# A change to a kernel

A Trainium2 kernel in raw Bass. Each change is traced through the code before it is run; then its result is given, and at the end why.

## The inputs

From the reference program:

~~~python
D_MODEL = 1024
BATCH = 1
SEQ = 256
DEPTH = 1
MEM_LEN = 256
EPS = 1e-5
NEG = -1e30
RET_HEADS = 4
RET_DK = 64
RET_DV = 128
RET_CHUNK = 128
MOBA_HEADS = 8
MOBA_HD = 64
MOBA_BLOCK = 256
MOBA_TOPK = 3
MOBA_QCHUNK = 32
MEM_HEADS = 4
MEM_HD = 128
N_BRANCH = 3
N_EXPERTS = 32
TOP_K = 4
D_FF = D_MODEL
SWIGLU_LIMIT = 7.0
SWIGLU_ALPHA = 1.702
MOE_BLOCK = 256
RET_Q = RET_HEADS * RET_DK
RET_V = RET_HEADS * RET_DV
MOBA_W = MOBA_HEADS * MOBA_HD
MEM_W = MEM_HEADS * MEM_HD
IN_SPLITS = (RET_Q, RET_Q, RET_V, RET_V, MOBA_W, MOBA_W, MOBA_W, MEM_W, N_BRANCH * D_MODEL)
D_IN = sum(IN_SPLITS)
SPLIT_POINTS = tuple(int(v) for v in np.cumsum(IN_SPLITS)[:-1])
kernel_name = "hybrid_retention_moba_memory_moe"
_drawn_inputs = setup_inputs
def setup_inputs(seed: int = 0) -> dict:
    key = jax.random.key(seed)
    ks = jax.random.split(key, 24)
    f32 = jnp.float32
    def nrm(k, shape, fan_in):
        return jax.random.normal(k, shape, f32) * (fan_in ** -0.5)
    def gain(k, shape):
        return 1.0 + 0.02 * jax.random.normal(k, shape, f32)
    L = DEPTH
    return {
        "x": jax.random.normal(ks[0], (BATCH, SEQ, D_MODEL), f32),
        "mem": jax.random.normal(ks[1], (BATCH, MEM_LEN, D_MODEL), f32),
        "g_mix": gain(ks[2], (L, D_MODEL)),
        "w_in": nrm(ks[3], (L, D_MODEL, D_IN), D_MODEL),
        "b_gate": 0.01 * jax.random.normal(ks[4], (L, N_BRANCH * D_MODEL), f32),
        "g_ret_out": gain(ks[5], (L, RET_DV)),
        "g_moba_q": gain(ks[6], (L, MOBA_HD)),
        "g_moba_k": gain(ks[7], (L, MOBA_HD)),
        "g_mem": gain(ks[8], (L, D_MODEL)),
        "w_mem_kv": nrm(ks[9], (L, D_MODEL, 2 * MEM_W), D_MODEL),
        "g_mem_q": gain(ks[10], (L, MEM_HD)),
        "g_mem_k": gain(ks[11], (L, MEM_HD)),
        "w_br_ret": nrm(ks[12], (L, RET_V, D_MODEL), RET_V),
        "w_br_moba": nrm(ks[13], (L, MOBA_W, D_MODEL), MOBA_W),
        "w_br_mem": nrm(ks[14], (L, MEM_W, D_MODEL), MEM_W),
        "w_out": nrm(ks[15], (L, D_MODEL, D_MODEL), D_MODEL),
        "g_ffn": gain(ks[16], (L, D_MODEL)),
        "w_router": nrm(ks[17], (L, D_MODEL, N_EXPERTS), D_MODEL),
        "b_router": 0.01 * jax.random.normal(ks[18], (L, N_EXPERTS), f32),
        "w_mlp1": nrm(ks[19], (L, N_EXPERTS, D_MODEL, 2 * D_FF), D_MODEL),
        "b_mlp1": 0.01 * jax.random.normal(ks[20], (L, N_EXPERTS, 2 * D_FF), f32),
        "w_mlp2": nrm(ks[21], (L, N_EXPERTS, D_FF, D_MODEL), D_FF),
        "b_mlp2": 0.01 * jax.random.normal(ks[22], (L, N_EXPERTS, D_MODEL), f32),
    }
def setup_inputs(seed=0):
    import zlib
    import numpy as np
    out = dict(_drawn_inputs(seed))
    spreads = {}
    factors = {'b_gate': 3.87,
     'g_moba_q': 11.473,
     'g_moba_k': 2.851,
     'g_mem': 4.56,
     'g_mem_q': 2.995,
     'g_mem_k': 2.812,
     'b_mlp1': 21.599,
     'b_mlp2': 24.789,
     'g_ret_out': 5.028,
     'b_router': 3.814,
     'g_ffn': 2.829}
    for name, (base, spread) in spreads.items():
        noise = np.random.default_rng([zlib.crc32(name.encode()), seed]).standard_normal(out[name].shape)
        drawn = base * np.exp(spread * noise) if base else spread * noise
        out[name] = __import__('jax').numpy.asarray(drawn.astype(out[name].dtype))
    for name, factor in factors.items():
        out[name] = (out[name] * factor).astype(out[name].dtype)
    return out
~~~

## The kernel

This version passes the check below. Parts that the changes do not touch are left out, as marked.

~~~python
import concourse.bass as bass
from concourse import mybir
from contextlib import ExitStack
F32 = mybir.dt.float32
F32R = mybir.dt.float32r
I32 = mybir.dt.int32
U32 = mybir.dt.uint32
ALU = mybir.AluOpType
ACT = mybir.ActivationFunctionType
AX = mybir.AxisListType
P = 128
S = 256
TT = S // P
D = 1024
KC = D // P
EPS = 1e-5
RET_H, RET_DK, RET_DV = 4, 64, 128
MOBA_H, MOBA_HD = 8, 64
MEM_H, MEM_HD = 4, 128
NE = 32
# ... lines 21 to 23 left out
SL = 64
# ... lines 25 to 38 left out
MIX_RING = 4
# ... lines 40 to 43 left out
SPLIT_UNITS = [m for m, (g, _) in enumerate(UNITS) if GROUPS[g][0] not in NATIVE_GROUPS]
# ... lines 45 to 54 left out
LOADS = [("up", 0, u) for u in range(W1U)]
# ... lines 56 to 95 left out
def schedule():
# ... lines 97 to 99 left out
    def tasks(*keys):
        return [("task",) + key for key in keys]
    tiles = range(TT)
# ... lines 103 to 109 left out
    steps = []
# ... lines 111 to 115 left out
    for s, g in enumerate(SLOTS):
# ... lines 117 to 121 left out
        done = [out_block(a) for a in (2 * s - 4, 2 * s - 3) if 0 <= a < MOBA_H]
# ... lines 123 to 135 left out
        if g == "gate5":
            steps += tasks(*[("oT", "ret", t) for t in tiles])
    rest = SPLIT_UNITS[SPLIT_3 + 2:]
    for i, (n, br) in enumerate(BRANCH_ORDER):
        branch = [("split", rest.pop(0)), ("group", f"br_{br}{n}")]
        steps += branch[::-1] if i in (3, 5) else branch
        if i == 4:
            steps += tasks(*[("yT", 0, t) for t in tiles])
# ... lines 144 to 162 stand in the diff
RI = {n: i + 1 for i, n in enumerate(ROUTE)}
STEPS = schedule()
TASKS = {s[1:]: n for n, s in enumerate([s for s in STEPS if s[0] == "task"])}
N_TASKS = len(TASKS)
def host_constants():
# ... lines 168 to 172 left out
    for h in range(RET_H):
        lg = np.log1p(-np.exp2(-5.0 - h))
# ... lines 175 to 195 left out
def build(nc, a, out):
    ctx = ExitStack()
    with ctx:
        def sem(name):
            return ctx.enter_context(nc.semaphore(name))
        def sb(name, shape, dt=F32, scope=ctx):
            return scope.enter_context(nc.sbuf_tensor(name, shape, dt))
# ... lines 203 to 219 left out
        rest = [sb(f"rest{i}", [P, 2048], F32R, scope=first) for i in range(MIX_RING)]
# ... lines 221 to 268 left out
        XG = sb("XG", [P, KC, SL])
        R = sb("R", [P, 512])
# ... lines 271 to 275 left out
        SG = sb("SG", [P, TT, SL])
# ... lines 277 to 279 left out
        oh = sb("oh", [P, TT, 4, NE])
        MG = sb("MG", [P, TT, NE])
        lg = sb("lg", [P, TT, NE])
# ... lines 283 to 289 left out
        X = sb("X", [P, TT, D])
# ... lines 291 to 295 left out
        ident, before, ones, slotn = (misc[:, i * P:(i + 1) * P] for i in range(4))
        iota32 = misc[:, 4 * P:4 * P + 32]
# ... lines 298 to 302 left out
        brt = sb("brt", [P, NE])
# ... lines 304 to 307 left out
        rowgain = gains[:, 3 * KC + 5:].rearrange("p (h c o) -> p h c o", h=2, o=1)
        stat = sb("stat", [P, 3, 16 * len(NORMS)])
# ... lines 310 to 312 left out
        spare = sb("spare", [1, 4])
        v8 = sb("v8", [P, TT, 8])
# ... lines 315 to 320 stand in the diff
        parts_lg = ohw[:, :, :, :].rearrange("p t k e -> p (t k e)")
        SS = parts_lg.rearrange("p (t s) -> p t s", t=TT)
# ... lines 323 to 327 left out
        posm, G = posi[:, :, 0:NE], gi[:, :, 0:NE]
# ... lines 329 to 336 left out
        xT = hx[:, :, :].rearrange("p t (k s) -> p (t k) s", s=S)
# ... lines 338 to 345 left out
        PS = ctx.enter_context(nc.psum_tensor("PS", [P, 4096], F32))
        banks = [PS[:, i * 512:(i + 1) * 512] for i in range(8)]
        pair = [PS[:, i * 1024:(i + 1) * 1024].rearrange("p (t n) -> p t n", t=TT) for i in range(2)]
        def bank(key):
            return banks[4 + TASKS[key] % 4]
        raw_in = [sem(f"raw_in{i}") for i in range(MIX_RING)]
        ring_in = [sem(f"ring_in{i}") for i in range(SLOTS_N)]
        half_used, half_in = sem("half_used"), [sem(f"half_in{i}") for i in range(len(HALVES))]
# ... lines 354 to 359 stand in the diff
        first_w, second_w = [sem(f"first_w{i}") for i in range(3)], [sem(f"second_w{i}") for i in range(2)]
        memT_in = sem("memT_in")
# ... lines 362 to 365 left out
        task_done = sem("task_done")
        pair_free = [sem(f"pair_free{i}") for i in range(2)]
        bank_read = [sem(f"bank_read{i}") for i in range(4)]
# ... lines 369 to 379 left out
        row0_done, logits_done = sem("row0_done"), sem("logits_done")
# ... lines 381 to 386 left out
        bias_in, bsel_in = sem("bias_in"), sem("bsel_in")
        rout = sem("rout")
        rexp = sem("rexp")
        b1h, b1l, b1_cut = sem("b1h"), sem("b1l"), sem("b1_cut")
        zeroed = sem("zeroed")
        up_used, down_used = sem("up_used"), sem("down_used")
        sg_done = sem("sg_done")
        ss_mat = sem("ss_mat")
        st_pe, st_act = sem("st_pe"), sem("st_act")
        ga_pe, rows_act, xt_pe, xg = sem("ga_pe"), sem("rows_act"), sem("xt_pe"), sem("xg")
# ... lines 397 to 412 left out
        def in_sbuf(eng, key):
            n = TASKS[key]
            eng.wait_ge(bank_read[n % 4], n // 4 + 1)
# ... lines 416 to 651 left out
        def _(act):
            def roots(name, count, n):
# ... lines 654 to 657 left out
                act.activation(stat[:, 1, 16 * i:16 * i + count], stat[:, 0, 16 * i:16 * i + count], ACT.Sqrt,
                               bias=eps, scale=1.0 / n).then_inc(sd_done, 1)
# ... lines 660 to 668 left out
            def row_squares(name, src):
                i = NORMS.index(name)
                for t in range(TT):
                    if sum(SQUARES[:i]) + t:
                        act.wait_ge(sq_done, sum(SQUARES[:i]) + t)
                    act.activation(sq, src[:, t, :], ACT.Square,
                                   accum_out=stat[:, 0, 16 * i + t:16 * i + t + 1]).then_inc(sq_done, 1)
                roots(name, TT, D)
            def load_table(func, column):
                act.activation(spare[:, column:column + 1], spare[:, 0:1], func)
            def mix_high(m):
# ... lines 680 to 685 left out
                act.activation(mix_high_part(m)[:, :], raw[m % MIX_RING][:, :], ACT.Copy).then_inc(wh_done, 1)
# ... lines 687 to 689 left out
            act.activation(hTh[:, :, :], hTf, ACT.Copy).then_inc(hTh_done, 1)
            for step in STEPS:
                if step[0] == "split":
                    if step[1] != EARLY_SPLIT:
                        mix_high(step[1])
                    if step[1] == SPLIT_UNITS[1]:
                        for t in range(TT):
# ... lines 697 to 699 left out
                            act.activation(sq, X[:, t, :], ACT.Square, accum_out=stat[:, 0, t:t + 1]).then_inc(sq_done, 1)
                        act.wait_ge(const_in, 16 * N_CONST)
# ... lines 702 to 708 stand in the diff
                        sigmoid_gate(act, i)
                elif step[0] == "gates":
                    for i in step[1]:
                        sigmoid_gate(act, i)
                elif step[0] == "exp":
# ... lines 714 to 717 left out
                    if HEADS[h][0] == "mem" and h >= 4:
                        act.wait_ge(task_done, TASKS[("pT", h - 4)] + 1)
                    for it in range(TT):
                        cols = SCORE_COLS[it] if HEADS[h][0] == "moba" else slice(it * S, (it + 1) * S)
                        act.activation(pr[:, cols], (pr if HEADS[h][0] == "moba" else b)[:, cols], ACT.Exp,
                                       bias=smx[:, 1, 2 * h + it:2 * h + it + 1],
                                       accum_out=smx[:, 2, 2 * h + it:2 * h + it + 1]).then_inc(exp_done, 1)
# ... lines 725 to 760 left out
                else:
# ... lines 762 to 780 left out
                    elif kind == "oT":
                        br, t = key[1:]
                        act.wait_ge(task_done, TASKS[key] + 1)
                        act.activation(oTp[br][0][:, :, t * P:(t + 1) * P], b.rearrange("p (c s) -> p c s", s=P), ACT.Copy,
                                       scale=qgain[:, 4:5]).then_inc(part_high, 1)
                    elif kind == "yT":
                        n, t = key[1:]
                        act.wait_ge(task_done, TASKS[key] + 1)
                        act.activation(hTh[:, 4 * n:4 * n + 4, t * P:(t + 1) * P], b.rearrange("p (c s) -> p c s", s=P),
                                       ACT.Copy).then_inc(part_high, 1)
                    elif kind == "xT":
                        t, kk = key[1:]
                        act.wait_ge(task_done, TASKS[key] + 1)
                        if t == 0:
                            for c in range(4):
                                ins = act.activation(mT[:, 4 * kk + c, t * P:(t + 1) * P], b[:, c * P:(c + 1) * P], ACT.Copy,
                                                     scale=fcol[:, 4 * kk + c:4 * kk + c + 1])
                            ins.then_inc(read_sem(key), 1)
                        if (t, kk) == (1, 1):
# ... lines 800 to 811 stand in the diff
                    act.wait_ge(b1l, 1)
                    act.activation(b1s[:, :], b1raw[:, :], ACT.Copy).then_inc(b1h, 1)
                if step == ("group", "br_mem1"):
                    load_table(ACT.Sqrt, 1)
                for n, t in {("half", "out0"): [(0, 0), (0, 1)], ("half", "out1"): [(1, 0)], ("task", "xT", 0, 1): [(1, 1)]}.get(step, []):
                    act.wait_ge(x2_done, TT * n + t + 1)
                    act.wait_ge(sq_done, sum(SQUARES[:-1]) + TT * n + t)
                    act.activation(squares[:, :], X[:, t, 512 * n:512 * n + 512], ACT.Square,
                                   accum_out=stat[:, 1, 8 + TT * n + t:9 + TT * n + t]).then_inc(sq_done, 1)
            def gathered_rows(i):
# ... lines 822 to 831 stand in the diff
            def scatter_matrix(i):
                act.wait_ge(st_pe, i + 1)
                act.activation(ST[:, :], banks[6][:, 0:S], ACT.Copy).then_inc(st_act, 1)
            def activations(j):
                act.wait_ge(tr_pe, j + 1)
                act.activation(AT[:, :, :].rearrange("p (h c) s -> p h c s", h=2),
                               banks[5].rearrange("p (c h s) -> p h c s", h=2, s=SL), ACT.Copy).then_inc(at, 1)
            def body(j):
                later = not isinstance(j, int) or j >= 1
                act.wait_ge(swi, 4 * j + 1)
                act.activation(sig, glu, ACT.Sigmoid, scale=ALPHA).then_inc(sgm, 1)
                gathered_rows(j + 1)
                if later:
                    output_rows(j - 1)
# ... lines 846 to 851 stand in the diff
            with act.Fori(2, n_items - 1) as j:
                body(j)
            j = n_items - 1
            act.wait_ge(swi, 4 * j + 1)
            act.activation(sig, glu, ACT.Sigmoid, scale=ALPHA).then_inc(sgm, 1)
            act.wait_ge(st_pe, j)
            act.activation(STL[0:SL, :], banks[6][0:SL, :], ACT.Copy).then_inc(st_act, 1)
            for n in range(2):
                act.activation(STL[SL:P, n * S:(n + 1) * S], banks[6][SL:P, (1 - n) * S:(2 - n) * S], ACT.Copy).then_inc(st_act, 1)
            act.wait_ge(tr_pe, j + 1)
            act.activation(AT2.rearrange("p (h c) s -> p h c s", h=2),
                           banks[1].rearrange("p (c h s) -> p h c s", h=2, s=SL), ACT.Copy).then_inc(at, 1)
            act.wait_ge(down_used, W2U * j)
            act.activation(Y[0:SL, :], banks[2][0:SL, :], ACT.Copy).then_inc(yc, 1)
            act.activation(Y2[SL:P, :], banks[2][SL:P, :], ACT.Copy).then_inc(yc, 1)
            act.wait_ge(down_used, W2U * (j + 1))
            act.activation(Y[SL:P, :], banks[0][SL:P, :], ACT.Copy).then_inc(yc, 1)
# ... lines 869 to 875 left out
        def _(dve):
            def linked(ins, s, value):
                ins.then_inc(s, 1)
                dve.wait_ge(s, value)
# ... lines 880 to 893 left out
            rx2 = stat[:, 2, 16 * NORMS.index("x2"):16 * NORMS.index("x2") + TT]
            def gather_matrix(i):
                for t in range(TT):
                    dve.tensor_scalar(SG[:, t, :], slotn[:, 0:SL], posi[:, t, bass.ds(i, 1)], rx2[:, t:t + 1],
                                      ALU.is_equal, ALU.mult).then_inc(sg_done, 1)
            def bias_rows(i):
                dve.tensor_scalar(BL[:, :], half_rows[:, :], bsel[:, bass.ds(i, 1)], None, ALU.mult).then_inc(sg_done, 1)
# ... lines 901 to 913 left out
            for step in STEPS:
                if step[0] == "split":
# ... lines 916 to 921 left out
                        with_gain(memT, 0, KC, KC)
                    if step[1] == SPLIT_UNITS[5]:
# ... lines 924 to 930 stand in the diff
                    cols = slice(2 * h, 2 * h + 2)
                    dve.wait_ge(exp_done, 2 * h + 2)
                    dve.reciprocal(smx[:, 3, cols], smx[:, 2, cols])\
                        .then_inc(rcp_done if HEADS[h][0] == "moba" else read_sem(("sc", h)), 1)
                    continue
                if step[0] == "silu":
                    dve.wait_ge(sig_done, 1)
                    linked(dve.tensor_tensor(V["rg"][:, :, :], V["rg"][:, :, :], rgs, ALU.mult), silu_done, 1)
                    dve.tensor_tensor(o_ret[:, :, :], o_ret[:, :, :], V["rg"][:, :, :], ALU.mult).then_inc(silu_done, 1)
                    continue
                if step[0] in ("group", "half", "evac"):
# ... lines 942 to 978 left out
                    elif g.startswith("gate"):
# ... lines 980 to 982 left out
                        for t in range(TT):
                            ins = dve.scalar_tensor_tensor(gate_homes[i][:, t, :], P2[:, t, :], rx[:, t:t + 1], gate_bias[:, 512 * i:512 * i + 512],
# ... lines 985 to 987 left out
                    elif g.startswith("br_"):
                        n, br = int(g[-1]), g[3:-1]
                        gate = 2 * {"ret": 0, "moba": 1, "mem": 2}[br] + n
                        half = slice(512 * n, 512 * n + 512)
# ... lines 992 to 1003 left out
                    elif g.startswith("out"):
                        n = int(g[-1])
                        half = slice(512 * n, 512 * n + 512)
# ... lines 1007 to 1070 left out
                elif kind in ("oT", "yT"):
# ... lines 1072 to 1078 left out
                    if key[1] == "ret":
                        dve.wait_ge(pair_sem("gate5"), GI["gate5"] // 2 + 1)
                        dve.scalar_tensor_tensor(low_part, blocks, qgain[:, 4:5], high_part.bitcast(F32), ALU.mult, ALU.subtract)\
                            .then_inc(done, 1)
                    else:
                        dve.tensor_tensor(low_part, blocks, high_part.bitcast(F32), ALU.subtract).then_inc(done, 1)
                elif kind == "xT":
                    t, kk = key[1:]
                    if t == 1:
                        dve.wait_ge(task_done, TASKS[key] + 1)
                        dve.tensor_tensor(mT[:, 4 * kk:4 * kk + 4, P:S], blocks,
                                          fcol[:, 4 * kk:4 * kk + 4].rearrange("p (c o) -> p c o", o=1).to_broadcast([P, 4, P]),
                                          ALU.mult).then_inc(done, 1)
                    if (t, kk) == (1, 0):
                        dve.wait_ge(bcast_in, 16 * N_BCAST)
                    if (t, kk) == (1, 1):
                        dve.wait_ge(sq_done, sum(SQUARES))
                        i = NORMS.index("x2")
                        dve.tensor_tensor(stat[:, 0, 16 * i:16 * i + TT], stat[:, 1, 8:8 + TT], stat[:, 1, 10:10 + TT], ALU.add)\
                            .then_inc(ss_done, 1)
# ... lines 1099 to 1146 stand in the diff
                                      ALU.is_equal, ALU.mult).then_inc(ss_mat, 1)
            def gathered(i):
                dve.wait_ge(xt_pe, i + 1)
# ... lines 1150 to 1163 stand in the diff
                half = slice(512 * n, 512 * n + 512)
                if isinstance(i, int) and (i, q) == (0, 0):
                    dve.wait_ge(up_used, W1U * APART[1][1] + APART[1][2] + 1)
                before_it = X if isinstance(i, int) and i == 0 else acc
                dve.tensor_tensor(acc[:, t, half], before_it[:, t, half], scatter_bank(t, n), ALU.add).then_inc(sc_add, 1)
            def late_task(key):
                kind, b, done = key[0], late_bank(key), late_read[LATE.index(key) % 2]
                if kind == "cnt":
                    dve.wait_ge(late_done, LATE.index(key) + 1)
                    dve.tensor_copy(rt[:, 0:1], b[0:NE, 0:1]).then_inc(done, 1)
                    late_in_sbuf(dve, key)
                    dve.wait_ge(rout, RI["g1"])
                    linked(dve.tensor_scalar(rt[:, 1:4], thresholds[0:NE, :], rt[:, 0:1], None, ALU.is_lt), rout, RI["g3"])
                    linked(dve.tensor_reduce(rt[:, 4:5], rt[:, 1:4], AX.X, ALU.add), rout, RI["n"])
                elif kind == "tabT":
                    dve.wait_ge(late_done, LATE.index(key) + 1)
                    dve.tensor_copy(tabT[:, :, :], b[0:NE, :].rearrange("p (a s) -> p a s", a=2)).then_inc(done, 1)
                elif kind == "off":
                    dve.wait_ge(late_done, LATE.index(key) + 1)
                    linked(dve.tensor_copy(rt[:, 5:6], b[0:NE, 0:1]), rout, RI["off"])
                    dve.tensor_copy(items[0:1, MAX_ITEMS:MAX_ITEMS + 1], b[0:1, 2:3]).then_inc(done, 1)
                    linked(dve.tensor_scalar(rt[:, 6:9], iota32[0:NE, 0:3], rt[:, 5:6], None, ALU.add), rout, RI["offr"])
                    sel = [rt[:, 16 + 16 * r:32 + 16 * r] for r in range(3)]
                    for r in range(3):
                        dve.tensor_scalar(sel[r], iota32[0:NE, 0:16], rt[:, 6 + r:7 + r], rt[:, 1 + r:2 + r], ALU.is_equal, ALU.mult)\
                            .then_inc(rout, 1)
                    dve.wait_ge(rout, RI["s3"])
                    linked(dve.tensor_tensor(selw[:, 0, NE:], sel[0], sel[1], ALU.add), rout, RI["t1"])
                    linked(dve.tensor_tensor(selw[:, 0, NE:], selw[:, 0, NE:], sel[2], ALU.add), rout, RI["t2"])
                    linked(dve.scalar_tensor_tensor(selw[:, 1, NE:], sel[1], 2.0, sel[0], ALU.mult, ALU.add), rout, RI["u1"])
                    linked(dve.scalar_tensor_tensor(selw[:, 1, NE:], sel[2], 3.0, selw[:, 1, NE:], ALU.mult, ALU.add), rout, RI["u2"])
                    dve.tensor_scalar(selw[:, 1, NE:], selw[:, 1, NE:], -float(SL), None, ALU.mult).then_inc(rout, 1)
                    dve.tensor_copy(selw[:, 0, 0:NE], ident[0:NE, 0:NE]).then_inc(rout, 1)
                    dve.memset(selw[:, 1, 0:NE], 0.0).then_inc(rout, 1)
                elif kind == "tab":
                    dve.wait_ge(late_done, LATE.index(key) + 1)
                    m = MAX_ITEMS - NE
                    dve.tensor_copy(posi[:, :, NE:], b[:, 0:2 * m].rearrange("p (t j) -> p t j", t=TT)).then_inc(rout, 1)
                    dve.tensor_copy(gi[:, :, NE:], b[:, 2 * m:4 * m].rearrange("p (t j) -> p t j", t=TT)).then_inc(rout, 1)
                    dve.tensor_copy(bsel[:, NE:], b[:, 4 * m:5 * m]).then_inc(rout, 1)
                    dve.tensor_copy(items[0:1, 0:NE], iota32[0:1, :]).then_inc(rout, 1)
                    dve.tensor_copy(items[0:1, NE:MAX_ITEMS], b[0:1, 5 * m:6 * m]).then_inc(done, 1)
            def body(j):
# ... lines 1207 to 1216 left out
                for key in [] if looped else LATE_DVE.get((j, END), []):
                    late_task(key)
                gathered(j + 1)
            def gated_unit(j):
# ... lines 1221 to 1223 left out
                dve.wait_ge(swi, 4 * j + 2)
                dve.scalar_tensor_tensor(lin, lin, 1.0, glu, ALU.add, ALU.mult).then_inc(swi, 1)
# ... lines 1226 to 1233 stand in the diff
                body(j)
            dve.wait_ge(rout, RI["bsel"])
            n_items = number_of_items(dve)
            with dve.Fori(LATE_END + 1, n_items - 1) as j:
# ... lines 1238 to 1246 left out
            dve.tensor_copy(Y2[0:SL, :], banks[0][0:SL, :]).then_inc(last_rows, 1)
            for t in range(TT):
                dve.wait_ge(sc_pe, 4 * (j - 1) + 2 * t + 2)
                dve.tensor_tensor(acc[:, t, 512:D], acc[:, t, 512:D], banks[LAST_BANK[t, 1]], ALU.add).then_inc(end_dve, 1)
        @block.tensor
        def _(pe):
            def keep_warm(count, b):
                for _ in range(count):
                    pe.transpose(b[:, 0:P], ident, ident)
            def biases(i):
                pe.wait_ge(sg_done, 3 * (i + 1) if not isinstance(i, int) or i else 1)
                for n in range(2):
                    pe.matmul(banks[n], BL[:, :], b1s[:, n * 512:(n + 1) * 512], start=True, stop=False)
            pe.wait_ge(warm, 2)
            for n in [P] * 9 + [SL]:
# ... lines 1262 to 1268 stand in the diff
                    gi_, kc = GI[g], dict(GROUPS)[g]
                    if g == "mq":
# ... lines 1271 to 1273 left out
                    if g == "rqk":
                        for k in range(KC):
                            w = raw[k // 4][:, :].rearrange("p (k n) -> p k n", k=4)[:, k % 4, :]
                            if k in PIECE_AT:
                                pe.wait_ge(hTf_done, PIECE_AT.index(k) + 1)
# ... lines 1279 to 1298 left out
                    parts = oTp[g[3:-1]] if g.startswith("br_") else (mTh, mTl) if g in ("ck", "cv") else (hTh, hTl)
# ... lines 1300 to 1320 left out
                    for t, hk in order:
# ... lines 1322 to 1324 left out
                        for kk in range(4):
                            k = 4 * hk + kk
                            rows = slice(t * P, (t + 1) * P)
# ... lines 1328 to 1426 left out
                    mm = transposes(lambda c: y[:, t, nn * 512 + c * P:nn * 512 + (c + 1) * P])
                elif kind == "xT":
# ... lines 1429 to 1439 stand in the diff
                    if kk == 1:
                        keep_warm(7, banks[0])
                    for t in range(TT):
                        in_sbuf(pe, ("xT", t, kk))
# ... lines 1444 to 1449 left out
                    if kk == 1:
                        mm.then_inc(lg_parts, 1)
                        keep_warm(4, banks[0])
# ... lines 1453 to 1455 left out
                                           start=True, stop=True)
# ... lines 1457 to 1463 stand in the diff
                    pe.wait_ge(late_read[n % 2], n // 2)
                if kind == "cnt":
                    for t in range(TT):
                        mm = pe.matmul(b[0:NE, 0:1], MG[:, t, :], ones[:, 0:1], start=(t == 0), stop=(t == 1))
                elif kind == "tabT":
                    pe.wait_ge(rout, RI["g1"])
                    for t in range(TT):
                        pe.transpose(b[0:NE, t * P:(t + 1) * P], posm[:, t, :], ident)
                        mm = pe.transpose(b[0:NE, S + t * P:S + (t + 1) * P], G[:, t, :], ident)
                elif kind == "off":
                    pe.wait_ge(rout, RI["n"])
                    pe.matmul(b[0:NE, 0:1], before[0:NE, 0:NE], rt[:, 4:5], start=True, stop=True)
                    mm = pe.matmul(b[0:1, 2:3], ones[0:NE, 0:1], rt[:, 4:5], start=True, stop=True)
                elif kind == "tab":
                    pe.wait_ge(rout, RI["sz"])
                    late_in_sbuf(pe, ("tabT",))
                    m = MAX_ITEMS - NE
                    for t in range(TT):
                        rows = slice(t * P, (t + 1) * P)
                        pe.matmul(b[:, t * m:(t + 1) * m], tabT[:, 0, rows], selw[:, 0, NE:], start=True, stop=False)
                        pe.matmul(b[:, t * m:(t + 1) * m], ones[0:NE, :], selw[:, 1, NE:], start=False, stop=True)
                        pe.matmul(b[:, (2 + t) * m:(3 + t) * m], tabT[:, 1, rows], selw[:, 0, NE:], start=True, stop=True)
                    pe.matmul(b[:, 4 * m:5 * m], fourfold, selw[:, 0, NE:], start=True, stop=True)
# ... lines 1487 to 1493 stand in the diff
                                       start=(t == 0), stop=(t == 1))
                mm.then_inc(ga_pe, 1)
            def token_transposes(i):
                pe.wait_ge(rows_act, i + 1)
# ... lines 1498 to 1509 stand in the diff
                    tile, landed, count = weight_tile("up", j, u)
                    if load in HALVES:
                        pe.wait_ge(half_in[HALVES.index(load)], 16)
# ... lines 1513 to 1515 left out
                for c in range(2):
                    if load in APART:
                        pe.wait_ge(apart_in[load, c], 32 if c == 0 else 16)
                        parts = apart[load, c]
                    else:
# ... lines 1521 to 1526 stand in the diff
                                           start=False, stop=(u == W1U - 1 and c == 1))
                mm.then_inc(up_used, 1)
            def down_products(rows, parts, out, v, c):
                for n in range(2):
                    mm = pe.matmul(out[n * SL:(n + 1) * SL, :], parts[:, 4 * v + c, :], rows[:, n * 512:(n + 1) * 512],
                                   start=(v == 0 and c == 0), stop=(v == W2U - 1 and c == 3))
                return mm
            def down(j, v):
                tile, landed, count = weight_tile("down", j, v)
                rows = [tile[:, c * D:(c + 1) * D] for c in range(4)]
                if isinstance(j, int) and ("down", j, v) in HALVES:
                    pe.wait_ge(half_in[HALVES.index(("down", j, v))], 16)
# ... lines 1539 to 1552 left out
            def scatter(i):
                pe.wait_ge(yc, i + 1)
                pe.wait_ge(st_act, i + 1)
                for t in range(TT):
                    for n in range(2):
                        rows = slice(n * SL, (n + 1) * SL)
# ... lines 1559 to 1562 left out
                        pe.matmul(scatter_bank(t, n), ST[rows, t * P:(t + 1) * P], Y[rows, :], start=not with_b2, stop=True).then_inc(sc_pe, 1)
            def body(j):
                looped = not isinstance(j, int) or j >= 2
                later = looped or j >= 1
# ... lines 1567 to 1575 stand in the diff
                    pe.wait_ge(sc_add, 4 * (j - 1))
                gather(j + 1)
                if isinstance(j, int):
                    for key in LATE_PE.get((j, END), []):
                        late_task(key)
                    if j == LATE_END:
                        late_in_sbuf(pe, LATE[-1])
# ... lines 1583 to 1587 left out
                token_transposes(j + 1)
                act_transposes(j, banks[5])
# ... lines 1590 to 1602 stand in the diff
            with pe.Fori(LOOPED, n_items - 1) as j:
                body(j)
            j = n_items - 1
            pe.wait_ge(xg, j + 1)
# ... lines 1607 to 1623 left out
            def last_pair(item):
                for n in range(2):
                    half = (n + item) % 2
                    rows = slice(half * SL, (half + 1) * SL)
# ... lines 1628 to 1655 left out
def kernel(x, mem, g_mix, w_in, b_gate, g_ret_out, g_moba_q, g_moba_k, g_mem, w_mem_kv, g_mem_q, g_mem_k, w_br_ret, w_br_moba,
# ... lines 1657 to 1664 left out
    rows = arrays["g_ffn"][0].reshape(2, P, 4).transpose(1, 0, 2).reshape(P, KC)
# ... lines 1666 to 1679 left out
~~~

## The check

Each version is built for the chip and then run in the instruction-level simulator with its race detector on. The run must end, and the outputs must be finite and agree with the reference within bounds. A version can fail by a data race, a semaphore race, a deadlock, NaN or inf, wrong values, a read of memory that it has not written, or a refusal by the build. The simulator fills memory that was never written with NaN and refuses most reads of bytes that still belong to an earlier tile. The race detector takes semaphore waits and drains, with what follows from them, as order. Queue order serves between TensorE's matmuls and transposes, except in the row-tile case below; on another engine it does not order a compute instruction's write after an earlier compute instruction's read, whatever the distance. It also counts as data races, when nothing orders them, two engines on one PSUM bank and 32-partition quadrant, reads included; two matmuls from different row tiles of one tiling mode into one bank and quadrant; and two Pool instructions in which different Q7 cores both read or both write the same 16 partitions, the cores being counted from each operand's start partition. A wait on an engine's compute instruction covers its earlier compute instructions. Most reads of SBUF or PSUM bytes last written under another tensor's name are refused, padding included.

## Change 1, to the kernel above

~~~diff
--- before.py
+++ after.py
@@ -144,19 +144,19 @@
     steps += [("group", "out0")] + tasks(*[("yT", 1, t) for t in tiles]) + [("rest", "out0")]
     steps += [("split", rest.pop(0)), ("split", rest.pop(0)), ("half", "out0")]
     steps += [("group", "out1")] + tasks(*[("xT", t, 0) for t in tiles])
-    steps += [("half", "out1")] + tasks(*[("xT", t, 1) for t in tiles]) + tasks(("pos",))
+    steps += [("half", "out1")] + tasks(*[("xT", t, 1) for t in tiles]) + [("route",)]
     assert not rest and sorted(s[1] for s in steps if s[0] == "split") == SPLIT_UNITS
     return steps
 LATE = [("cnt",), ("off",), ("tabT",), ("tab",)]
 B2_ITEM = 2
 END = IU
 LATE_END = 3
-LATE_PE = {(0, 1): LATE[1:3], (LATE_END, END): LATE[3:]}
+LATE_PE = {(0, 2): LATE[1:3], (LATE_END, END): LATE[3:]}
 LATE_DVE = {(LATE_END, END): LATE[3:]}
 NORMS = ["x", "mq", "mk", "mem", "cq", "ck", "ret0", "ret1", "x2"]
 SQUARES = [2, 1, 1, 2, 1, 1, 1, 1, 4]
 SUMS = [0, 1, 1, 0, 1, 1, 1, 1, 1]
-ROUTE = ["lg0", "lg1", "max0", "max1", "mi0", "mi1", "if", "oh0", "oh1", "m0", "m1", "nv", "rse", "w4", "ow0", "ow1",
+ROUTE = ["lg0", "lg1", "max0", "max1", "mg0", "mi0", "mi1", "pm0", "if", "oh0", "oh1", "nv", "m0", "m1", "pm", "rse", "w4", "ow0", "ow1",
          "g0", "g1", "g3", "n", "off", "offr", "s1", "s2", "s3", "t1", "t2", "u1", "u2", "u3", "si", "sz",
          "posi", "gi", "bsel", "it"]
 PARTS = [s[1:] for s in schedule() if s[0] == "task" and s[1] in ("pv", "oT", "yT")]
@@ -315,6 +315,7 @@
         i8 = sb("i8", [P, TT, 8], U32)
         i8f = sb("i8f", [P, TT, 8])
         nv = sb("nv", [P, TT])
+        mg0, posm0 = sb("mg0", [P, TT]), sb("posm0", [P, TT])
         e4 = sb("e4", [P, TT, 4])
         se = sb("se", [P, 2 * TT])
         ohw = sb("ohw", [P, TT, 4, NE])
@@ -354,6 +355,7 @@
         first_half = {load: sem(f"first_half{i}") for i, load in enumerate(TWO_ROWS)}
         apart_in = {(load, c): sem(f"apart_in{i}{c}") for i, load in enumerate(APART) for c in range(2)}
         first_rows, first_xt, first_xg = sem("first_rows"), sem("first_xt"), sem("first_xg")
+        first_ga, pos0_done, pos_done = sem("first_ga"), sem("pos0_done"), sem("pos_done")
         last_half = sem("last_half")
         x_half = [sem(f"x_half{t}") for t in range(TT)]
         xT_in = [sem(f"xT_in{i}") for i in range(len(PIECES))]
@@ -702,7 +704,7 @@
                         roots("x", TT, D)
                     if step[1] == SPLIT_UNITS[2]:
                         act.dma_start(decay[:, :], a["decay"]).then_inc(table_in, 16)
-                elif step[0] in ("half", "rest", "sums", "silu"):
+                elif step[0] in ("half", "rest", "sums", "silu", "route"):
                     pass
                 elif step[0] == "evac":
                     for i in range(3, 6) if step[1] == "gate5" else ():
@@ -800,12 +802,6 @@
                             act.wait_ge(ss_done, sum(SUMS))
                             roots("x2", TT, D)
                             load_table(ACT.Exp, 2)
-                    elif kind == "pos":
-                        act.wait_ge(rout, RI["nv"])
-                        for t in range(TT):
-                            act.activation(e4[:, t, :], v8[:, t, 0:4], ACT.Exp, bias=nv[:, t:t + 1],
-                                           accum_out=se[:, t:t + 1]).then_inc(rexp, 1)
-                        load_table(ACT.Sigmoid, 3)
                 if step == ("group", "br_moba0"):
                     act.wait_ge(task_done, TASKS[("pv",) + out_block(NH - 1)] + 1)
                     act.wait_ge(b1_in, 64)
@@ -822,10 +818,16 @@
                 act.wait_ge(ga_pe, i + 1)
                 act.activation(R[:, :], banks[3], ACT.Copy).then_inc(rows_act, 1)
             def first_gathered_rows():
+                act.wait_ge(first_ga, 1)
+                act.activation(R[0:SL, 0:256], banks[3][0:SL, 0:256], ACT.Copy).then_inc(first_rows, 1)
                 act.wait_ge(ga_pe, 1)
-                for c, done in ((0, first_rows), (2, rows_act)):
-                    act.activation(R[:, :].rearrange("p (x c) -> p x c", c=4)[:, :, c:c + 2],
-                                   banks[3].rearrange("p (x c) -> p x c", c=4)[:, :, c:c + 2], ACT.Copy).then_inc(done, 1)
+                act.activation(R[SL:P, :], banks[2][SL:P, :], ACT.Copy).then_inc(rows_act, 1)
+            def slot_weights():
+                act.wait_ge(rout, RI["nv"])
+                for t in range(TT):
+                    act.activation(e4[:, t, :], v8[:, t, 0:4], ACT.Exp, bias=nv[:, t:t + 1],
+                                   accum_out=se[:, t:t + 1]).then_inc(rexp, 1)
+                load_table(ACT.Sigmoid, 3)
             def output_rows(i):
                 act.wait_ge(down_used, W2U * (i + 1))
                 act.activation(Y[:, :], banks[2], ACT.Copy).then_inc(yc, 1)
@@ -846,6 +848,7 @@
                     scatter_matrix(j - 1)
                 activations(j)
             first_gathered_rows()
+            slot_weights()
             body(0)
             body(1)
             n_items = number_of_items(act)
@@ -924,7 +927,7 @@
                         dve.wait_ge(hTh_done, 2)
                         dve.tensor_tensor(mTl[:, :, :], hTf, mTh[:, :, :].bitcast(F32), ALU.subtract).then_inc(hTl_done, 1)
                     continue
-                if step[0] in ("exp", "rest", "gates"):
+                if step[0] in ("exp", "rest", "gates", "route"):
                     continue
                 if step[0] == "sums":
                     h = step[1]
@@ -1099,48 +1102,63 @@
                         dve.wait_ge(lg_parts, 1)
                         dve.tensor_copy(parts_lg, banks[2][:, 0:S]).then_inc(lg_copied, 1)
                         reciprocal_roots("x2", TT)
-                elif kind == "pos":
-                    r = stat[:, 2, 16 * NORMS.index("x2"):]
-                    dve.wait_ge(zeroed, 8)
-                    dve.wait_ge(bsel_in, 16)
-                    bias_rows(0)
-                    dve.wait_ge(logits_done, 1)
-                    for t in range(TT):
-                        dve.scalar_tensor_tensor(lg[:, t, :], banks[3][:, t * NE:(t + 1) * NE], r[:, t:t + 1], brt[:, :],
-                                                 ALU.mult, ALU.add).then_inc(rout, 1)
-                    dve.wait_ge(rout, RI["lg1"])
-                    for t in range(TT):
-                        dve.max(v8[:, t, :], lg[:, t, :]).then_inc(rout, 1)
-                    dve.wait_ge(rout, RI["max1"])
-                    for t in range(TT):
-                        dve.max_index(i8[:, t, :], v8[:, t, :], lg[:, t, :]).then_inc(rout, 1)
-                    dve.wait_ge(rout, RI["mi1"])
-                    linked(dve.tensor_copy(i8f[:, :, :], i8[:, :, :]), rout, RI["if"])
-                    for t in range(TT):
-                        dve.tensor_tensor(oh[:, t, :, :], iota32.rearrange("p (o e) -> p o e", o=1).to_broadcast([P, 4, NE]),
-                                          i8f[:, t, 0:4].rearrange("p (k o) -> p k o", o=1).to_broadcast([P, 4, NE]),
-                                          ALU.is_equal).then_inc(rout, 1)
-                    dve.wait_ge(rout, RI["oh1"])
-                    for t in range(TT):
-                        dve.tensor_reduce(MG[:, t, :], oh[:, t, :, :].rearrange("p k e -> p e k"), AX.X, ALU.add).then_inc(rout, 1)
-                    dve.tensor_scalar(nv[:, :], v8[:, :, 0], -1.0, None, ALU.mult).then_inc(rout, 1)
-                    dve.wait_ge(task_done, TASKS[key] + 1)
-                    dve.scalar_tensor_tensor(posm, b[:, 0:TT * NE].rearrange("p (t e) -> p t e", t=TT), 1.0,
-                                             MG[:, :, :], ALU.add, ALU.mult).then_inc(done, 1)
-                    in_sbuf(dve, key)
-                    gather_matrix(0)
-                    dve.wait_ge(rexp, TT)
-                    linked(dve.reciprocal(se[:, TT:2 * TT], se[:, 0:TT]), rout, RI["rse"])
-                    linked(dve.tensor_tensor(e4[:, :, :], e4[:, :, :],
-                                             se[:, TT:2 * TT].rearrange("p (t o) -> p t o", o=1).to_broadcast([P, TT, 4]), ALU.mult),
-                           rout, RI["w4"])
-                    for t in range(TT):
-                        dve.tensor_tensor(ohw[:, t, :, :], oh[:, t, :, :],
-                                          e4[:, t, :].rearrange("p (k o) -> p k o", o=1).to_broadcast([P, 4, NE]),
-                                          ALU.mult).then_inc(rout, 1)
-                    dve.wait_ge(rout, RI["ow1"])
-                    for t in range(TT):
-                        dve.tensor_reduce(G[:, t, :], ohw[:, t, :, :].rearrange("p k e -> p e k"), AX.X, ALU.add).then_inc(rout, 1)
+            def route():
+                r = stat[:, 2, 16 * NORMS.index("x2"):]
+                dve.wait_ge(zeroed, 8)
+                dve.wait_ge(bsel_in, 16)
+                bias_rows(0)
+                dve.wait_ge(logits_done, 1)
+                for t in range(TT):
+                    dve.scalar_tensor_tensor(lg[:, t, :], banks[3][:, t * NE:(t + 1) * NE], r[:, t:t + 1], brt[:, :],
+                                             ALU.mult, ALU.add).then_inc(rout, 1)
+                dve.wait_ge(rout, RI["lg1"])
+                for t in range(TT):
+                    dve.max(v8[:, t, :], lg[:, t, :]).then_inc(rout, 1)
+                dve.wait_ge(rout, RI["max1"])
+                dve.tensor_tensor(mg0[:, :], lg[:, :, 0], v8[:, :, 3], ALU.is_ge).then_inc(rout, 1)
+                for t in range(TT):
+                    dve.max_index(i8[:, t, :], v8[:, t, :], lg[:, t, :]).then_inc(rout, 1)
+                dve.wait_ge(pos0_done, 1)
+                linked(dve.scalar_tensor_tensor(posm0[:, :], banks[3][:, P:P + TT], 1.0, mg0[:, :], ALU.add, ALU.mult), rout, RI["pm0"])
+                for t in range(TT):
+                    dve.tensor_scalar(SG[:, t, :], slotn[:, 0:SL], posm0[:, t:t + 1], rx2[:, t:t + 1],
+                                      ALU.is_equal, ALU.mult).then_inc(sg_done, 1)
+                linked(dve.tensor_copy(i8f[:, :, :], i8[:, :, :]), rout, RI["if"])
+                for t in range(TT):
+                    dve.tensor_tensor(oh[:, t, :, :], iota32.rearrange("p (o e) -> p o e", o=1).to_broadcast([P, 4, NE]),
+                                      i8f[:, t, 0:4].rearrange("p (k o) -> p k o", o=1).to_broadcast([P, 4, NE]),
+                                      ALU.is_equal).then_inc(rout, 1)
+                dve.wait_ge(first_ga, 1)
+                dve.tensor_copy(R[0:SL, 256:512], banks[6][0:SL, 0:256]).then_inc(first_rows, 1)
+                dve.tensor_scalar(nv[:, :], v8[:, :, 0], -1.0, None, ALU.mult).then_inc(rout, 1)
+                first_gathered()
+                dve.wait_ge(rout, RI["oh1"])
+                for t in range(TT):
+                    dve.tensor_reduce(MG[:, t, :], oh[:, t, :, :].rearrange("p k e -> p e k"), AX.X, ALU.add).then_inc(rout, 1)
+                dve.wait_ge(xt_pe, 1)
+                dve.tensor_tensor(XG[:, :, :].rearrange("p (h c) s -> p h c s", h=2)[:, 1, :, :],
+                                  banks[5][:, 0:256].rearrange("p (c s) -> p c s", s=SL),
+                                  rowgain[:, 1, :, :].to_broadcast([P, 4, SL]), ALU.mult).then_inc(xg, 1)
+                dve.wait_ge(pos_done, 1)
+                linked(dve.scalar_tensor_tensor(posm, banks[2][:, 0:TT * NE].rearrange("p (t e) -> p t e", t=TT), 1.0,
+                                                MG[:, :, :], ALU.add, ALU.mult), rout, RI["pm"])
+                dve.wait_ge(rexp, TT)
+                linked(dve.reciprocal(se[:, TT:2 * TT], se[:, 0:TT]), rout, RI["rse"])
+                linked(dve.tensor_tensor(e4[:, :, :], e4[:, :, :],
+                                         se[:, TT:2 * TT].rearrange("p (t o) -> p t o", o=1).to_broadcast([P, TT, 4]), ALU.mult),
+                       rout, RI["w4"])
+                for t in range(TT):
+                    dve.tensor_tensor(ohw[:, t, :, :], oh[:, t, :, :],
+                                      e4[:, t, :].rearrange("p (k o) -> p k o", o=1).to_broadcast([P, 4, NE]),
+                                      ALU.mult).then_inc(rout, 1)
+                dve.wait_ge(rout, RI["ow1"])
+                for t in range(TT):
+                    dve.tensor_reduce(G[:, t, :], ohw[:, t, :, :].rearrange("p k e -> p e k"), AX.X, ALU.add).then_inc(rout, 1)
+            def first_gathered():
+                dve.wait_ge(first_xt, 1)
+                for c in (0, 2):
+                    dve.tensor_tensor(XG[:, c:c + 2, :], banks[4][:, c * SL:(c + 2) * SL].rearrange("p (c s) -> p c s", s=SL),
+                                      rowgain[:, 0, c:c + 2, :].to_broadcast([P, 2, SL]), ALU.mult).then_inc(first_xg, 1)
             def scatter_matrix(i, matrix):
                 for t in range(TT):
                     dve.tensor_scalar(matrix[:, t, :], slotn, posi[:, t, bass.ds(i, 1)], gi[:, t, bass.ds(i, 1)],
@@ -1150,14 +1168,6 @@
                 dve.tensor_tensor(XG[:, :, :].rearrange("p (h c) s -> p h c s", h=2),
                                   banks[4].rearrange("p (c h s) -> p h c s", h=2, s=SL),
                                   rowgain.to_broadcast([P, 2, 4, SL]), ALU.mult).then_inc(xg, 1)
-            def first_gathered():
-                parts = XG[:, :, :].rearrange("p (h c) s -> p h c s", h=2)
-                dve.wait_ge(first_xt, 1)
-                dve.tensor_tensor(parts[:, :, 0:2, :], banks[4][:, 0:256].rearrange("p (c h s) -> p h c s", h=2, s=SL),
-                                  rowgain[:, :, 0:2, :].to_broadcast([P, 2, 2, SL]), ALU.mult).then_inc(first_xg, 1)
-                dve.wait_ge(xt_pe, 1)
-                dve.tensor_tensor(parts[:, :, 2:4, :], banks[5][:, 0:256].rearrange("p (c h s) -> p h c s", h=2, s=SL),
-                                  rowgain[:, :, 2:4, :].to_broadcast([P, 2, 2, SL]), ALU.mult).then_inc(xg, 1)
             def add(i, q):
                 t, n = q // 2, q % 2
                 dve.wait_ge(sc_pe, 4 * i + (q + 1))
@@ -1226,8 +1236,8 @@
                 dve.wait_ge(swi, 4 * j + 3)
                 dve.wait_ge(sgm, j + 1)
                 dve.tensor_tensor(act_t, lin, sig, ALU.mult).then_inc(swi, 1)
+            route()
             late_task(("cnt",))
-            first_gathered()
             late_task(("off",))
             late_task(("tabT",))
             for j in range(LATE_END + 1):
@@ -1262,7 +1272,7 @@
                 pe.matmul(banks[7][:, 0:n], warm_tile, warm_tile[:, 0:n], start=True, stop=True)
             unit = 0
             for step in STEPS:
-                if step[0] in ("split", "exp", "sums", "silu", "gates", "evac"):
+                if step[0] in ("split", "exp", "sums", "silu", "gates", "evac", "route"):
                     continue
                 if step[0] in ("group", "half", "rest"):
                     g = step[1]
@@ -1429,11 +1439,6 @@
                     t, kk = key[1:]
                     pe.wait_ge(x2_done, TT * kk + t + 1)
                     mm = transposes(lambda c: X[:, t, (4 * kk + c) * P:(4 * kk + c + 1) * P])
-                elif kind == "pos":
-                    pe.wait_ge(rout, RI["m1"])
-                    pe.matmul(b[:, 0:NE], before, MG[:, 0, :], start=True, stop=True)
-                    pe.matmul(b[:, NE:2 * NE], ones, MG[:, 0, :], start=True, stop=False)
-                    mm = pe.matmul(b[:, NE:2 * NE], before, MG[:, 1, :], start=False, stop=True)
                 mm.then_inc(task_done, 1)
                 if key[0] == "xT" and key[2] == 1:
                     kk = key[1]
@@ -1457,7 +1462,17 @@
                         mm.then_inc(logits_done, 1)
                         pe.wait_ge(b1h, 1)
                         biases(0)
-                        keep_warm(16, banks[2])
+                        keep_warm(4, banks[2])
+            def first_positions():
+                pe.wait_ge(rout, RI["mg0"])
+                pe.matmul(banks[3][:, P:P + 1], before, mg0[:, 0:1], start=True, stop=True)
+                pe.matmul(banks[3][:, P + 1:P + 2], ones, mg0[:, 0:1], start=True, stop=False)
+                pe.matmul(banks[3][:, P + 1:P + 2], before, mg0[:, 1:2], start=False, stop=True).then_inc(pos0_done, 1)
+            def positions():
+                pe.wait_ge(rout, RI["m1"])
+                pe.matmul(banks[2][:, 0:NE], before, MG[:, 0, :], start=True, stop=True)
+                pe.matmul(banks[2][:, NE:2 * NE], ones, MG[:, 0, :], start=True, stop=False)
+                pe.matmul(banks[2][:, NE:2 * NE], before, MG[:, 1, :], start=False, stop=True).then_inc(pos_done, 1)
             def late_task(key):
                 kind, b, n = key[0], late_bank(key), LATE.index(key)
                 if n >= 2:
@@ -1487,7 +1502,7 @@
                     mm = pe.matmul(b[0:1, 5 * m:6 * m], iotap[0:NE, :], selw[:, 0, NE:], start=True, stop=True)
                 mm.then_inc(late_done, 1)
             def gather(i):
-                pe.wait_ge(sg_done, 3 * i + 2 if not isinstance(i, int) or i else 3)
+                pe.wait_ge(sg_done, 3 * i + 2)
                 for t in range(TT):
                     for n in range(2):
                         mm = pe.matmul(banks[3][n * SL:(n + 1) * SL, :], SG[:, t, :], X[:, t, n * 512:(n + 1) * 512],
@@ -1498,12 +1513,26 @@
                 for c in range(4):
                     mm = pe.transpose(banks[4][:, c * P:(c + 1) * P], R[:, c:512:4], ident)
                 mm.then_inc(xt_pe, 1)
-            def first_token_transposes():
-                for c0, b, copied, done in ((0, banks[4], first_rows, first_xt), (2, banks[5], rows_act, xt_pe)):
-                    pe.wait_ge(copied, 1)
-                    for c in range(2):
-                        mm = pe.transpose(b[:, c * P:(c + 1) * P], R[:, c0 + c:512:4], ident)
-                    mm.then_inc(done, 1)
+            def half_transposes(n, b):
+                rows = slice(n * SL, (n + 1) * SL)
+                for c in range(4):
+                    mm = pe.transpose(b[:, c * SL:(c + 1) * SL], R[rows, c:512:4], ident[rows, rows])
+                return mm
+            def first_gather():
+                for t in range(TT):
+                    pe.wait_ge(sg_done, 2 + t)
+                    for half, b in enumerate((banks[3], banks[6])):
+                        mm = pe.matmul(b[0:SL, 0:256], SG[:, t, :], X[:, t, 256 * half:256 * half + 256], start=(t == 0), stop=(t == 1))
+                mm.then_inc(first_ga, 1)
+                for t in range(TT):
+                    if t:
+                        pe.wait_ge(first_rows, 2)
+                        half_transposes(0, banks[4]).then_inc(first_xt, 1)
+                    mm = pe.matmul(banks[2][SL:P, :], SG[:, t, :], X[:, t, 512:D], start=(t == 0), stop=(t == 1))
+                mm.then_inc(ga_pe, 1)
+            def first_other_half():
+                pe.wait_ge(rows_act, 1)
+                half_transposes(1, banks[5]).then_inc(xt_pe, 1)
             def up(j, u):
                 load = ("up", j, u) if isinstance(j, int) else None
                 if load not in APART:
@@ -1521,6 +1550,8 @@
                         parts = [tile[:, c * FF2 + h * D:c * FF2 + (h + 1) * D] for h in range(2)]
                     if c and load in HALF_RELEASED:
                         mm.then_inc(half_used, 1)
+                    if c and load == LOADS[0]:
+                        first_other_half()
                     for n in range(2):
                         for h in range(2):
                             mm = pe.matmul(PS[h * SL:(h + 1) * SL, n * 512:(n + 1) * 512], XG[:, 2 * u + c, :], parts[h][:, n * 512:(n + 1) * 512],
@@ -1567,9 +1598,12 @@
                 if not isinstance(j, int) or j:
                     pe.wait_ge(xg, j + 1)
                 for u in range(W1U):
-                    if isinstance(j, int) and j == 0 and u < 2:
-                        pe.wait_ge((first_xg, xg)[u], 1)
+                    if isinstance(j, int) and j == 0 and u < 3:
+                        pe.wait_ge(*((first_xg, 1), (first_xg, 2), (xg, 1))[u])
                     up(j, u)
+                    if isinstance(j, int) and (j, u) == (0, 0):
+                        positions()
+                        late_task(("cnt",))
                     for key in [] if looped else LATE_PE.get((j, u), []):
                         late_task(key)
                 if looped:
@@ -1590,13 +1624,9 @@
                 biases(j + 1)
                 if later:
                     scatter(j - 1)
-            keep_warm(3, banks[2])
-            for n in range(N_TASKS - 4, N_TASKS):
-                pe.wait_ge(bank_read[n % 4], n // 4 + 1)
-            late_task(("cnt",))
-            keep_warm(3, banks[2])
-            gather(0)
-            first_token_transposes()
+            first_positions()
+            keep_warm(4, banks[2])
+            first_gather()
             for j in range(LOOPED):
                 body(j)
             n_items = number_of_items(pe)
~~~

### Trace

1. Hunks in order.
 - Schedule: the `("pos",)` task becomes a `("route",)` step. `LATE_PE` moves from (0,1) to (0,2). `ROUTE` gains mg0, pm0 and pm, and nv moves ahead of m0.
 - New tiles `mg0` and `posm0`, [P,2] each. New semaphores `first_ga`, `pos0_done`, `pos_done`.
 - ACT: skips "route". `first_gathered_rows` copies part of bank 3, then bank 2. The exponentials move to `slot_weights`.
 - DVE: `route()` follows the step loop. XG item 0 is now filled as c 0:2, c 2:4, then the h=1 half.
 - PE: fewer warm transposes, plus `first_positions`, `positions` (bank 2), `first_gather` (banks 3, 6, 2 and 4) and `first_other_half` (bank 5). The four `bank_read` waits go. `cnt` moves behind up(0,0).

2. Do the `rout` numbers match the issue order? The list gives lg 1-2, max 3-4, mg0 5, mi 6-7, pm0 8, if 9, oh 10-11, nv 12, m 13-14, pm 15, rse 16, w4 17, ow 18-19, g 20-21. `route()` issues lg x2, max x2, mg0, max_index x2, linked pm0, linked if, oh x2, nv, MG x2, linked pm, rse, w4, ohw x2, G x2. The two agree, and every printed increment of `rout` is on DVE.

3. DVE read-after-write inside `route()`. The Trainium skill warns that DRAIN does not protect a same-engine read, so each needs a wait.
 - `mg0` and max_index follow `wait_ge(rout, max1)`.
 - pm0 reads `mg0` after `pos0_done`, and PE issued that work only after `rout` reached mg0.
 - SG reads `posm0` behind the linked wait at 8, which also covers i8 (7).
 - oh follows the linked if; MG follows oh1.
 - pm reads MG after `pos_done`, behind PE's wait for m1. ohw follows w4, and G follows ow1.
 - ohw shares bytes with `parts_lg`; its reader, the logits products, is closed by `logits_done`.

4. Values for item 0. `mg0` is lg[:, :, 0] >= the fourth maximum, which equals column 0 of MG without ties. Column 128 of bank 3 is before·mg0(t0). Column 129 is ones·mg0(t0) plus before·mg0(t1). The start=True at column 129 clears the whole bank's bits, but column 128 is finished and keeps its data. The start=False product finds column 129's bit set and adds. This matches `positions`, so SG is the same matrix as before.

5. Layout. The old gather put X columns 0:512 in R rows 0:64 and 512:1024 in rows 64:128. The new one puts X 0:256 in bank 3, copied to R[0:64, 0:256]; X 256:512 in bank 6, copied to R[0:64, 256:512]; and X 512:1024 in bank 2 rows 64:128, copied to R[64:128]. `half_transposes(0)` writes column block c*64 from R[0:64, c:512:4], giving XG block c with rowgain h=0. Half 1 gives blocks 4 to 7. The transpose shapes are [64,128] in, [64,64] identity and [128,64] out, with both operands starting on the same partition. up(0,u) reads blocks 2u and 2u+1: first_xg 1 covers 0 and 1, first_xg 2 covers 2 and 3, xg 1 covers 4 to 7.

6. Removed `bank_read` waits: can bank 6 still hold an unread task? The last four tasks are now xT(0,0), (1,0), (0,1), (1,1), one per bank 4 to 7. The router code runs `in_sbuf(pe, ("xT", t, kk))` for both t and each kk, so all four reads are awaited before `first_gather`.

7. Bank 3. DVE reads the logits before `rout` 5, and PE writes column 128 after that. DVE's pm0 read finishes before SG, and PE's gather waits sg_done 2 and 3 (bias 1, SG 2 and 3). ACT reads bank 3 after `first_ga`, while PE next writes bank 2. `first_rows` reaches 2 only with both ACT's and DVE's increment, which closes reads of banks 3 and 6.

8. Bank 2. The warm transposes follow the second logits products, which take parts_lg; their wait line is left out. ACT reads rows 64:128 after ga_pe 1. `positions` writes all rows of bank 2: does it collide? It follows up(0,0), whose c=1 branch runs `first_other_half` with `wait_ge(rows_act, 1)`, so ACT's read is complete. DVE's pm read comes after pos_done, and down(0) depends on later DVE activations.

9. Banks 4 and 5. The halves come from different row tiles, but n=0 writes bank 4 and n=1 bank 5, so no two row tiles share a bank there. `token_transposes(1)` writes bank 4 after xg 1 was awaited; `act_transposes` follows the same wait for bank 5.

10. Which bank does `cnt` use, now that it runs while DVE may be reading bank 5? `late_bank` is left out. Before the change, PE issued cnt and then transposed into banks 4 and 5 with no printed late_read wait, while DVE read cnt late, so a passing kernel places cnt in neither. Its old guard covered banks 4 to 7, which leaves 6 or 7. Bank 6's DVE read is behind first_rows 2, and bank 7's task read behind step 6. tabT shares `late_read[0]` with cnt, and PE awaits that. off and tabT at (0,2) stand after the xg wait, as the old (0,1) did.

11. Deadlock walk.
 - PE: logits, biases(0) on sg_done 1, rout 5, pos0_done, first_gather, first_ga.
 - ACT copies to first_rows; DVE copies bank 6, issues nv, and waits first_xt. PE reaches first_rows 2 and gives first_xt and ga_pe. ACT copies to rows_act, then slot_weights with rout 12 already issued.
 - DVE gives first_xg 1 and 2, then m1. PE does up(0,0) with xt_pe inside, then positions. DVE gives xg before waiting on pos_done.
 - rexp 2 arrives and route ends. cnt, off and tabT alternate without a cycle.

12. Reuse of SG and R. DVE writes SG for item 1 after seeing xt_pe 1, which is behind every item-0 gather product. ACT overwrites R after ga_pe 2, behind PE's transposes. DVE's bytes of R are ordered the same way through first_rows.

13. Moved ACT code and legality. `slot_weights` waits rout 12, covering v8 and nv, and DVE waits rexp 2. Each new elementwise operation has at most one PSUM input, and no Pool instruction touches PSUM. For "route", the printed loops on ACT, DVE and PE test step[0] and skip it. The two new tiles hold 8 data bytes per partition each; the total cannot be formed. sg_done for i >= 1 stays at 3i+2.

14. Remaining doubt: the releases of apart weight tiles, and any hidden wait on the last task, are left out. The riskiest new access is the bank 2 overwrite in `positions`, closed by `pe.wait_ge(rows_act, 1)` in `first_other_half`. No fault follows from the printed lines, so the forecast is a pass.

Verdict before the run: it passes the check (chance of passing: 81 in 100).

### Result

The version passed the check.

## Why change 1 passed

A near version failed with a data race:

~~~text
PsumBankConflict: PSUM bank conflict (core 0): Activation READ(PS) and the earlier DVE READ(PS) both use PSUM bank 3, partitions 0-31, and nothing orders them: the earlier instruction is DVE instruction #190 and engine Activation is only synchronized with DVE instructions through #186.
Prior Instruction I-1489 : DVE TensorCopy wait:S[first_ga]>=1 out=[dt.float32@R_set+2:[[512, 64], [4, 128], [1, 2]]] in=[dt.float32@PS_set+1538:[[4096, 64], [4, 128], [1, 2]]]  update:S[first_rows]++1
[cut]
~~~

From that version to this one:

~~~diff
--- before.py
+++ after.py
@@ -820,6 +820,5 @@
             def first_gathered_rows():
                 act.wait_ge(first_ga, 1)
-                act.activation(R[0:SL, :].rearrange("p (x c) -> p x c", c=4)[:, :, 0:2],
-                               banks[3][0:SL, :].rearrange("p (x c) -> p x c", c=4)[:, :, 0:2], ACT.Copy).then_inc(first_rows, 1)
+                act.activation(R[0:SL, 0:256], banks[3][0:SL, 0:256], ACT.Copy).then_inc(first_rows, 1)
                 act.wait_ge(ga_pe, 1)
                 act.activation(R[SL:P, :], banks[2][SL:P, :], ACT.Copy).then_inc(rows_act, 1)
@@ -1131,6 +1130,5 @@
                                       ALU.is_equal).then_inc(rout, 1)
                 dve.wait_ge(first_ga, 1)
-                dve.tensor_copy(R[0:SL, :].rearrange("p (x c) -> p x c", c=4)[:, :, 2:4],
-                                banks[3][0:SL, :].rearrange("p (x c) -> p x c", c=4)[:, :, 2:4]).then_inc(first_rows, 1)
+                dve.tensor_copy(R[0:SL, 256:512], banks[6][0:SL, 0:256]).then_inc(first_rows, 1)
                 dve.tensor_scalar(nv[:, :], v8[:, :, 0], -1.0, None, ALU.mult).then_inc(rout, 1)
                 first_gathered()
@@ -1522,14 +1520,15 @@
                 return mm
             def first_gather():
-                for n, b in ((0, banks[3]), (1, banks[2])):
-                    for t in range(TT):
-                        if n == 0:
-                            pe.wait_ge(sg_done, 2 + t)
-                        if (n, t) == (1, 1):
-                            pe.wait_ge(first_rows, 2)
-                            half_transposes(0, banks[4]).then_inc(first_xt, 1)
-                        mm = pe.matmul(b[n * SL:(n + 1) * SL, :], SG[:, t, :], X[:, t, n * 512:(n + 1) * 512],
-                                       start=(t == 0), stop=(t == 1))
-                    mm.then_inc((first_ga, ga_pe)[n], 1)
+                for t in range(TT):
+                    pe.wait_ge(sg_done, 2 + t)
+                    for half, b in enumerate((banks[3], banks[6])):
+                        mm = pe.matmul(b[0:SL, 0:256], SG[:, t, :], X[:, t, 256 * half:256 * half + 256], start=(t == 0), stop=(t == 1))
+                mm.then_inc(first_ga, 1)
+                for t in range(TT):
+                    if t:
+                        pe.wait_ge(first_rows, 2)
+                        half_transposes(0, banks[4]).then_inc(first_xt, 1)
+                    mm = pe.matmul(banks[2][SL:P, :], SG[:, t, :], X[:, t, 512:D], start=(t == 0), stop=(t == 1))
+                mm.then_inc(ga_pe, 1)
             def first_other_half():
                 pe.wait_ge(rows_act, 1)
~~~

The easiest place to break is the evacuation of the first gather. ACT and DVE both start on `wait_ge(first_ga, 1)`, and nothing orders one copy against the other. In this version `for half, b in enumerate((banks[3], banks[6])):` puts the two halves of X columns 0:512 in two banks. ACT copies `banks[3][0:SL, 0:256]` and DVE copies `banks[6][0:SL, 0:256]`, so the copies may overlap safely.

The near version gathered all 512 columns into bank 3, and both engines read it there. The message names exactly that pair: ACT's read, and DVE TensorCopy I-1489 waiting on `first_ga`, on bank 3, partitions 0-31. ACT was synchronized with DVE only through #186, while the copy is #190. Disjoint columns did not help.

The deciding rule is in the message and in the Trainium skill's PSUM page: two engines may not use one bank and quadrant at once, reads included. The page adds that such reads on trn2 raise an error and mostly return wrong data.

The other uses are ordered. ACT copies bank 3 only after `first_ga`, which follows DVE's `pm0` read through `sg_done`. PE waits for `first_rows` to reach 2 before transposing R. `positions()` overwrites bank 2 only after `first_other_half` has waited on `rows_act`.

The trace in hindsight. The forecast was right. Steps 5, 7 and 11 together hold the deciding facts: ACT copies bank 3, DVE copies bank 6, and both start from `first_ga`. No step asks whether those two copies may run together; step 7 tests only PE's later writes against them, and step 14 ranks the bank 2 overwrite as the riskiest access instead. Step 10 inferred the bank of `cnt` from the earlier passing kernel, since `late_bank` is left out; step 8 left the wait before the second logits products open, and step 14 the releases of the apart tiles. The pass shows that none of these fails in the simulator. It does not confirm which bank `cnt` uses.

To carry over. When a PSUM evacuation is split between ACT and DVE behind one semaphore, check that their sources are in different banks or different 32-partition quadrants. Disjoint columns do not separate them, even when both only read.
